# A change to a kernel

A Trainium2 kernel in raw Bass. Each change is traced through the code before it is run; then its result is given, and at the end why.

## The inputs

From the reference program:

~~~python
D_MODEL = 1024
BATCH = 1
SEQ = 256
DEPTH = 1
RW_HEAD_DIM = 64
RW_WIDTH = D_MODEL // 2
RW_HEADS = RW_WIDTH // RW_HEAD_DIM
RW_DECAY_RANK = 64
RW_ICLR_RANK = 64
RW_GATE_RANK = 128
RW_GN_EPS = 64e-5
RET_QK_DIM = 64
RET_QK_WIDTH = D_MODEL // 2
RET_HEADS = RET_QK_WIDTH // RET_QK_DIM
RET_V_DIM = 2 * RET_QK_DIM
RET_V_WIDTH = RET_HEADS * RET_V_DIM
RET_CHUNK = 128
ROPE_BASE = 10000.0
RET_GN_EPS = 1e-5
D_FF = 2816
CONV_WIDTH = 3
RMS_EPS = 1e-6
RW_SIZES = (RW_WIDTH, RW_WIDTH, RW_WIDTH, RW_DECAY_RANK, RW_ICLR_RANK, RW_GATE_RANK)
RET_SIZES = (RET_QK_WIDTH, RET_QK_WIDTH, RET_V_WIDTH, RET_V_WIDTH)
RW_COLS = sum(RW_SIZES)
RET_COLS = sum(RET_SIZES)
IN_SIZES = (RW_COLS, RET_COLS, D_MODEL, D_MODEL)
IN_COLS = sum(IN_SIZES)
DEPTH_2 = 2
N_A_LAYERS = DEPTH_2 // 2
N_B_LAYERS = DEPTH_2 - N_A_LAYERS
SSM_EXPAND = 2
D_INNER = SSM_EXPAND * D_MODEL
SSM_HEAD_DIM = 64
SSM_HEADS = D_INNER // SSM_HEAD_DIM
SSM_GROUPS = 4
SSM_HPG = SSM_HEADS // SSM_GROUPS
def setup_inputs(seed=0):
    out = dict(first_inputs(seed))
    for name, value in second_inputs(seed + 1).items():
        if name != "x":
            out[name + "_2"] = value
    return out
def setup_inputs(seed=0):
    import zlib
    import numpy as np
    out = dict(_drawn_inputs(seed))
    spreads = {}
    factors = {'rw_w2': 8.0,
     'rw_lnx_b': 8.0,
     'ffn_conv_b': 6.115,
     'ssm_conv_b_2': 3.968,
     'kv_norm_w_2': 8.0,
     'k_norm_w_2': 8.0,
     'attn_norm_w_2': 8.0,
     'q_norm_w_2': 8.0,
     'attn_sinks_2': 34.393,
     'ple_norm_w_2': 8.0}
    for name, (base, spread) in spreads.items():
        noise = np.random.default_rng([zlib.crc32(name.encode()), seed]).standard_normal(out[name].shape)
        drawn = base * np.exp(spread * noise) if base else spread * noise
        out[name] = jnp.asarray(drawn.astype(out[name].dtype))
    for name, factor in factors.items():
        out[name] = (out[name] * factor).astype(out[name].dtype)
    return out
~~~

## The kernel

This version passes the check below. Parts that the changes do not touch are left out, as marked.

~~~python
from contextlib import ExitStack
import numpy as np
import concourse.bass as bass
from concourse import mybir
F32 = mybir.dt.float32
F32R = mybir.dt.float32r
I32 = mybir.dt.int32
ALU = mybir.AluOpType
ACT = mybir.ActivationFunctionType
AX = mybir.AxisListType
P = 128
D = 1024
# ... lines 13 to 16 left out
def constants():
# ... lines 18 to 35 left out
    where, at = {}, 0
    for n, a in parts.items():
        where[n] = (at, a.shape[1])
        at += a.shape[1]
    return where, np.concatenate([np.asarray(a, np.float32) for a in parts.values()], axis=1)
# ... lines 41 to 111 left out
def build(nc, io, out, where, ncols):
    ctx = ExitStack()
    with ctx:
# ... lines 115 to 117 left out
        def sem(name):
            if name not in sems:
                sems[name] = ctx.enter_context(nc.semaphore(name))
            return sems[name]
        consts = sb("consts", [P, ncols])
# ... lines 123 to 129 left out
        masks = nc.alloc_sbuf_tensor_at("masks", [P, 4, P], F32R, offset=lora_at)
# ... lines 131 to 140 left out
        def const(name):
            a, n = where[name]
            return consts[:, a:a + n]
        ident = const("ident")
# ... lines 145 to 154 left out
        def sm(at, *shape):
            n = int(np.prod(shape))
            v = small[:, at:at + n]
            if len(shape) == 2:
                v = v.rearrange("p (a b) -> p a b", a=shape[0])
            if len(shape) == 3:
                v = v.rearrange("p (a b c) -> p a b c", a=shape[0], b=shape[1])
            return v
# ... lines 163 to 198 left out
        cbm = postw[:, :].rearrange("p (a b) -> p a b", a=2)
# ... lines 200 to 203 left out
        wT = ar(22528, 2, 8, P)
        eT2 = ar(24576, 2, 512)
# ... lines 206 to 222 left out
        aoT = two(9216, 11264, KT, T)
        ssq, rstd = sm(0, 4), sm(4, 4)
        mean, var, rs8 = sm(8, 2, 32), sm(72, 2, 32), sm(136, 2, 32)
        dtv, adt, acs = sm(200, 2, 32), sm(264, 2, 32), sm(328, 2, 32)
        tot, dte, eac = sm(392, 32), sm(424, 32), sm(456, 32)
        arow = sm(488, 32)
        dtT = lora[:, 1, 0:T]
        nacs = sm(136, 2, 32)
        ang, cosd, sind = sm(520, 4, 32), sm(648, 4, 64), sm(904, 4, 64)
        angn = sm(1160, 4, 32)
        posf = sm(1288, 4)
        fcol = sm(1292, 4)
        halfsq = sm(72, 2)
        rowsw = [ar(6672, D), ar(15360, D)]
        dump = ar(16400, D)
        om = sm(1296, 4)
        den, dsk = sm(1308, 12, 4), sm(1160, 12, 4)
        eps6 = sm(1364, 1)
        keep = sm(1308, 14)
        kwide = ar(21008, 2, 512)
        knorm = sm(72, 2, 8)
        kroot = sm(136, 2, 8)
        mx = sm(1366, 4, 4)
        nsinks = sm(1384, 16)
# ... lines 247 to 294 left out
        def full(eng, key):
            bank, n = use_of[key]
            eng.wait_ge(psum_full[bank], n)
            return PS[bank]
        def empty(ins, key):
            ins.then_inc(psum_emptied[use_of[key][0]], 1)
# ... lines 301 to 320 left out
        STEPS = [(g, n, hf) for g in range(4) for n in range(2) for hf in range(2)]
# ... lines 322 to 327 left out
        def _(pe):
            mm = pe.matmul
# ... lines 330 to 340 left out
            def mm3(out, a, b, start, stop):
                mm(out, a[0], b[0], start=start, stop=False)
                mm(out, a[0], b[1], start=False, stop=False)
                return mm(out, a[1], b[0], start=False, stop=stop)
# ... lines 345 to 521 left out
            for n in range(2):
# ... lines 523 to 540 left out
                for k in range(1, LEVELS):
# ... lines 542 to 551 left out
                    for q in range(2):
                        emptied(pe, ("t1", n, k, q))
                        for key, a, b, bank in ((("x", n, k, q), invT, t1, 2 * q), (("xt", n, k, q), t1, invT, 2 * q + 1)):
# ... lines 555 to 557 left out
                            for e in range(4):
                                hd = 4 * q + e
                                last = mm(ps[:, P * e:P * e + P], a[:, hd, :], b[:, hd, :], start=True, stop=True)
# ... lines 561 to 572 left out
                for p in range(4):
                    if n:
                        mm(ps[:, P * p:P * p + P], zr[:, p, n, 0:P], s0[:, p, :], start=True, stop=False)
                    for o in range(2):
                        hd = 2 * p + o
                        last = mm(ps[:, 64 * hd:64 * hd + 64], mats[:, hd, 2, :], vrow[:, n, 64 * hd:64 * hd + 64],
# ... lines 579 to 583 left out
                for hd in range(8):
                    last = mm(ps[:, 64 * hd:64 * hd + 64], invT[:, hd, :], rhs[:, 64 * hd:64 * hd + 64],
# ... lines 586 to 590 left out
                for p in range(4):
                    if n:
                        mm(ps[:, P * p:P * p + P], zr[:, p, n, P:2 * P], s0[:, p, :], start=True, stop=False)
                    for o in range(2):
                        hd = 2 * p + o
                        c = slice(64 * hd, 64 * hd + 64)
                        mm(ps[:, c], mats[:, hd, 3, :], vrow[:, n, c], start=(n == 0), stop=False)
                        last = mm(ps[:, c], mats[:, hd, 1, :], sa[:, c], start=False, stop=(n == 0 or o == 1))
                fill(last, ("y", n))
                if n == 0:
                    emptied(pe, ("kbT", 0), ("kbT", 1))
                    ps = take(pe, ("st",), 5)
                    for p in range(4):
                        c = slice(P * p, P * p + P)
                        mm(ps[:, c], krow[:, c], vrow[:, 0, c], start=True, stop=False)
                        last = mm(ps[:, c], brow[:, c], sa[:, c], start=False, stop=True)
                    fill(last, ("st",))
                dense(("y", n))
            def scores_of(n):
                for o in range(2):
                    r = slice(64 * o, 64 * o + 64)
                    ps = take(pe, ("s", n, o), 2 + o)
                    for p in range(4):
                        last = mm(ps[:, P * p:P * p + P], kTr[r, p, P * n:P * n + P], qT[r, p, P * n:P * n + P],
                                  start=True, stop=True)
                    fill(last, ("s", n, o))
            def outputs_of(n):
# ... lines 618 to 620 left out
                for g in range(2):
                    ps = take(pe, ("o", n, g), 4 + g)
                    for e in range(2):
                        p = 2 * g + e
                        if n:
                            mm(ps[:, 256 * e:256 * e + 256], qT[:, p, P:2 * P], rst[:, p, :], start=True, stop=False)
                        for o in range(2):
                            hd = 2 * p + o
                            last = mm(ps[:, 256 * e + P * o:256 * e + P * o + P], sT[:, hd, :],
# ... lines 630 to 632 left out
            for g in range(2):
                ps = take(pe, ("R", g), g)
                for e in range(2):
                    p = 2 * g + e
                    last = mm(ps[:, 256 * e:256 * e + 256], kr[:, 0, P * p:P * p + P], vr[:, 0, 256 * p:256 * p + 256],
# ... lines 638 to 709 left out
            for j in range(12):
# ... lines 711 to 724 left out
                if j == 9:
                    pe.wait_ge(sem("adt_ready"), 1)
                    ps = take(pe, ("ac",), 4)
                    for n in range(2):
                        mm(ps[:, 32 * n:32 * n + 32], const("incl"), adt[:, n, :], start=True, stop=True)
                    fill(mm(ps[:, 64:96], const("ones"), adt[:, 0, :], start=True, stop=True), ("ac",))
            def states(g):
                ps = take(pe, ("sst", g), 4 + g % 2)
                fill(mm(ps[:, :], bR[:, P * g:P * g + P], xdd[:, 512 * g:512 * g + 512], start=True, stop=True), ("sst", g))
# ... lines 734 to 745 stand in the diff
                ps = take(pe, ("yd", g, n), 6 + n)
                for e in range(8):
                    hd = 8 * g + e
                    last = mm(ps[:, 64 * e:64 * e + 64], wT[:, n, e, :], xd[:, n, 64 * hd:64 * hd + 64],
                              start=True, stop=True)
                fill(last, ("yd", g, n))
            def carried(g):
                emptied(pe, ("sst", g))
                ps = take(pe, ("yo", g), 6)
                fill(mm(ps[:, :], xbc[:, 20 + g, P:2 * P], ss0[:, g, :], start=True, stop=True), ("yo", g))
# ... lines 756 to 782 left out
            for n in range(2):
                ps = take(pe, ("cb", n), 6 + n)
                for g in range(4):
                    last = mm(ps[:, P * g:P * g + P], xbc[:, 16 + g, P * n:P * n + P], xbc[:, 20 + g, P * n:P * n + P],
                              start=True, stop=True)
                fill(last, ("cb", n))
            emptied(pe, ("bR",))
            pe.wait_ge(sem("xd_ready"), 2)
            states(0)
            states(1)
            z_piece(1, 1, 1)
            states(2)
            states(3)
            pe.wait_ge(sem("masks_ready"), 1)
            spread(0)
            z_piece(2, 0, 0)
            spread(1)
            pe.wait_ge(sem("xd_ready"), 3)
            GATES = [(j, half, i) for j in (2, 3) for half in range(2) for i in range(2)][1:]
            for z, (g, n, hf) in enumerate(STEPS):
                if z % 4 == 2 and g:
                    group_turns(g - 1, 0)
# ... lines 805 to 812 left out
                if hf:
# ... lines 814 to 889 left out
                turns(("aoT", i, q), bank, [ao[:, i, P * (4 * q + j):P * (4 * q + j) + P] for j in range(4)])
            def scores(z):
                n, u, o, gh = UNITS[z]
                r = slice(64 * o, 64 * o + 64)
                nh, w = (4, P) if n == 0 else (2, 2 * P)
                emptied(pe, ("aqT", 0, u), ("aqT", 1, u))
                ps = take(pe, ("as", z), 4 + z % 2)
                hidden = masks[:, 3, :] if n == 0 else masks[:, 2:4, :].rearrange("p a b -> p (a b)")
                mm(ps[:, :].rearrange("p (a b) -> p a b", a=nh), masks[:, 0, :],
                   hidden.unsqueeze(1).broadcast_to([P, nh, w]), start=True, stop=False)
                for e in range(nh):
                    last = mm(ps[:, w * e:w * e + w], aqT[r, u, nh * gh * n + e, P * n:P * n + P], akT[r, u, 0:w],
                              start=False, stop=(e == nh - 1))
                fill(last, ("as", z))
# ... lines 904 to 906 left out
            def values(z):
# ... lines 908 to 911 left out
                for e in range(nh):
                    for s in range(kt_):
                        last = mm(ps[:, 65 * e:65 * e + 65], aeT[:, z % 2, P * (kt_ * e + s):P * (kt_ * e + s) + P],
# ... lines 915 to 982 left out
        def _(sp):
# ... lines 984 to 988 left out
            for n, (name, w, r0, nk, c0, width) in enumerate(units):
                if n == LOADS:
                    sp.dma_start(consts[:, P:ncols], io["table"][:, P:ncols]).then_inc(sem("consts_landed"), 16)
# ... lines 992 to 1010 left out
        def _(pool):
# ... lines 1012 to 1033 left out
            for n in range(2):
                for k in range(1, LEVELS):
                    if k == 1:
                        pool.wait_ge(sem("mats_ready"), 8 * (n + 1))
                    for q in range(2):
# ... lines 1039 to 1042 left out
                        pool.tensor_tensor(lk[:, 4 * q:4 * q + 4, :], mats[:, 4 * q:4 * q + 4, 0, :],
                                           const(f"off{k}").unsqueeze(1).broadcast_to([P, 4, P]), ALU.mult) \
# ... lines 1045 to 1059 left out
            for g in range(4):
                for i in range(2):
                    part_of = xs[:, i, 512 * g:512 * g + 512].rearrange("p (a b) -> p a b", a=8)
                    pool.tensor_tensor(part_of, part_of, dsk_[:, 8 * g:8 * g + 8].unsqueeze(2).broadcast_to([P, 8, 64]),
# ... lines 1064 to 1069 left out
        def _(act):
            chain = [0]
            def link(ins):
                chain[0] += 1
                ins.then_inc(sem("act_chain"), 1)
                act.wait_ge(sem("act_chain"), chain[0])
            A = act.activation
            split_at = [1]
            def first_upper(half):
# ... lines 1079 to 1083 left out
                A(part(upper, PARTS, 0)[:, c], part(loaded, LOADS, 0)[:, c], ACT.Copy).then_inc(uppers, 1)
            def split_to(name, more=0):
                while split_at[0] <= min(index[name] + more + PARTS - 2, len(units) - 1):
# ... lines 1087 to 1089 left out
                    A(part(upper, PARTS, n), part(loaded, LOADS, n), ACT.Copy).then_inc(uppers, 1)
# ... lines 1091 to 1115 left out
            def row_sums(n, i):
# ... lines 1117 to 1124 left out
                A(rstd[:, i:i + 1], ssq[:, i:i + 1], ACT.Sqrt, scale=1.0 / D, bias=eps6).then_inc(sem("root"), 1)
            def first_sums(i):
# ... lines 1127 to 1129 left out
                A(halfsq[:, i:i + 1], ssq[:, 2 + i:3 + i], ACT.Identity, scale=1.0 / D, bias=eps6).then_inc(sem("sq_half"), 1)
            def other_sums(i):
# ... lines 1132 to 1135 left out
                A(rstd[:, i:i + 1], ssq[:, i:i + 1], ACT.Sqrt, scale=1.0 / D, bias=halfsq[:, i:i + 1]).then_inc(sem("root"), 1)
# ... lines 1137 to 1142 left out
            def post_first(key, n, i):
# ... lines 1144 to 1147 left out
                A(halfsq[:, i:i + 1], ssq[:, z:z + 1], ACT.Identity, scale=1.0 / D, bias=eps6).then_inc(sem("post_half"), 1)
# ... lines 1149 to 1164 left out
            def copy(dst, key, w=512, func=ACT.Copy, part_=P):
                ps = full(act, key)
                empty(A(dst, ps[0:part_, 0:w], func), key)
# ... lines 1168 to 1188 left out
            def dense_out(name, i):
                if name in ("rq", "rk"):
                    copy((qr if name == "rq" else kr)[:, i, :], (name, i))
                elif name[1] == "v":
                    f = int(name[2])
                    copy(vr[:, i, 512 * f:512 * f + 512], (name, i))
                elif name[1] == "g":
                    f = int(name[2])
                    copy(gr[:, i, 512 * f:512 * f + 512], (name, i), func=ACT.Silu)
                else:
                    f = int(name[2])
                    copy(sg[:, i, f // 2, 512 * (f % 2):512 * (f % 2) + 512], (name, i), func=ACT.Sigmoid)
            act.wait_ge(sem("keep_ready"), 1)
            for m, j in enumerate(RW):
                for c in (2 * j, 2 * j + 1):
                    ps = full(act, ("rw", c))
                    A(pr[:, c, 1:257], ps[:, 0:T], ACT.Identity, scale=keep[:, c:c + 1]).then_inc(sem("rw_kept"), 1)
# ... lines 1206 to 1210 left out
                if m == 2:
                    for q in range(2):
                        for name, dst in (("w", ld), ("a", av)):
                            ps = full(act, (name, q))
                            for e in range(2):
                                p = 2 * q + e
                                ins = A(dst[:, p, :], ps[:, T * e:T * e + T], ACT.Sigmoid, bias=pc(f"rw_{name}0", p))
                            empty(ins, (name, q))
                    for p in range(4):
                        act.wait_ge(sem("shifted"), 3 + p)
                        A(ex[:, p, :], pr[:, 4 + p, 1:257], ACT.Square, scale=pc("rw_k_k", p)).then_inc(sem("kk_squared"), 1)
                if m == 3:
# ... lines 1223 to 1225 left out
                    for p in range(4):
                        A(ex2[:, p, :], av[:, p, :], ACT.Identity, scale=pc("rw_k_a", p), bias=om[:, p:p + 1]) \
                            .then_inc(sem("ka"), 1)
                if m == 4:
                    for p in range(4):
                        copy(gT[:, p, :], ("g", p), T)
                    act.wait_ge(sem("knorm_ready"), 1)
                    A(kwide.rearrange("p i (a b) -> p i a b", a=8), kroot.unsqueeze(3).broadcast_to([P, 2, 8, 64]), ACT.Copy) \
                        .then_inc(sem("knorm_wide"), 1)
                if m == 6:
# ... lines 1236 to 1238 left out
                    A(ex3[:, :, :], cc[:, :, :], ACT.Exp, scale=K_DECAY).then_inc(sem("e_done"), 1)
                    full(act, ("ss",))
                    A(ex[:, :, :], ld[:, :, :], ACT.Exp, scale=K_DECAY).then_inc(sem("e_done"), 1)
                    act.wait_ge(sem("fcol_in"), 1)
                    A(fcol[:, :], fcol[:, :], ACT.Exp, scale=K_DECAY).then_inc(sem("f_done"), 1)
# ... lines 1244 to 1246 left out
            A(ex2[:, :, :], cc[:, :, :], ACT.Exp, scale=-K_DECAY).then_inc(sem("e_done"), 1)
            dense("values")
            for i in range(2):
                copy(vrow[:, i, :], ("vT", i))
            dense("decayed")
            copy(krow[:], ("kbT", 0))
            copy(brow[:], ("kbT", 1))
            for n in range(2):
                dense(("L", n), outs_behind=0)
                for k in range(1, LEVELS):
                    for q in range(2):
                        copy(t1[:, 4 * q:4 * q + 4, :], ("t1", n, k, q))
# ... lines 1259 to 1264 left out
                if n:
                    for dst, key in ((qT, "qT"), (kTr, "kTr")):
                        for i in range(2):
                            ps = full(act, (key, i))
                            empty(A(dst[:, :, P * i:P * i + P], ps[:, :].rearrange("p (a b) -> p a b", a=4), ACT.Copy),
                                  (key, i))
                copy(rhs[:], ("rhs", n))
                dense(("rhs", n))
                copy(sa[:], ("sa", n))
                dense(("sa", n))
                copy(yrow[:, n, :], ("y", n))
# ... lines 1276 to 1281 left out
            for n in range(2):
                for g in range(2):
                    copy(orow[:, n, 512 * g:512 * g + 512], ("o", n, g))
# ... lines 1285 to 1293 left out
            A(yrwT[0][:, :, :], yrw[:, :, :], ACT.Copy).then_inc(sem("yrwT_upper"), 1)
# ... lines 1295 to 1313 left out
            def act_upper(j):
                for c in range(2):
                    act.wait_ge(sem("act_product"), 2 * j + c + 1)
                    A(actT[0][:, 2 * j + c, :], acc[:, j % 2, c, :], ACT.Copy).then_inc(sem("actT_upper"), 1)
            for j in range(11):
                for c in range(4):
# ... lines 1320 to 1327 left out
                    A(acc[:, j % 2, c, :], ps[:, 0:T], ACT.Identity, bias=fcb(ch), scale=fcw(2, ch)) \
# ... lines 1329 to 1345 left out
            def z_gate(j):
                for i in range(2):
                    copy(zrow[:, i, 512 * j:512 * j + 512], ("z", j, i), func=ACT.Silu)
            z_gate(0)
            split_to("z0.1", 2)
            def z_tanh(j):
                for i in range(2):
                    ps = full(act, ("z", j, i))
                    A(zrow[:, i, 512 * j:512 * j + 512], ps[:, :], ACT.Tanh, scale=0.5).then_inc(sem("z_tanh"), 1)
            def x_rows(q):
                for i in range(2):
                    copy(xs[:, i, 512 * q:512 * q + 512], ("xsT", i, q))
            for c in range(24):
                if c % 2 == 1 and c < 23:
                    split_to(f"xbc{c // 2}", 2)
                ps = full(act, ("xbc", c))
                if c >= 4:
                    act.wait_ge(sem("xbc_ready"), c - 3)
                A(cacc[:, c % 4, :], ps[:, 0:T], ACT.Identity, bias=scb(c), scale=scw(3, c)).then_inc(sem("stap0"), 1)
                if c >= 1:
                    emptied(act, ("xbc", c - 1))
                    A(xbc[:, c - 1, :], cacc[:, (c - 1) % 4, :], ACT.Silu).then_inc(sem("xbc_ready"), 1)
                if c == 11:
                    copy(dtT[0:32, :], ("dtT",), T, part_=32)
                if c in (9, 13, 17, 22):
                    x_rows((c - 9) // 4)
                if c == 15:
                    act.wait_ge(sem("rowp_landed"), 96)
                    A(arow[:, :], alog, ACT.Exp)
                    act.wait_ge(sem("dt_in"), 1)
                    link(A(adt[:, :, :], adt[:, :, :], ACT.Exp))
                    A(adt[:, :, :], adt[:, :, :], ACT.Ln, bias=1.0).then_inc(sem("dt_log"), 1)
            emptied(act, ("xbc", 23))
            A(xbc[:, 23, :], cacc[:, 3, :], ACT.Silu).then_inc(sem("xbc_ready"), 1)
            act.wait_ge(sem("dte_in"), 1)
            A(dte[:, :], tot[:, :], ACT.Exp).then_inc(sem("dte_done"), 1)
# ... lines 1382 to 1389 stand in the diff
            z_gate(1)
            split_to("z1.1", 2)
            SPLIT = {2: "z3.1", 4: "so0", 7: "so1", 8: "so2", 11: "so3", 12: "so4", 15: "so5"}
            def group_squares(g, i):
                act.wait_ge(sem("yz_ready"), 2 * g + i + 1)
                A(xd[:, i, 512 * g:512 * g + 512], xs[:, i, 512 * g:512 * g + 512], ACT.Square,
                  accum_out=mean[:, i, g:g + 1]).then_inc(sem("yg_sq"), 1)
            def group_root(g):
                act.wait_ge(sem("yg_sq"), 2 * g + 2)
                A(var[:, :, g], mean[:, :, g], ACT.Sqrt, scale=1.0 / 512, bias=eps6).then_inc(sem("yg_root"), 1)
            def group_upper(g, i):
# ... lines 1401 to 1403 left out
                for j in range(4):
                    a = colat[("ssm_gnorm_w_2", 0)] + 4 * g + j
                    A(ygT[g % 2][0][:, j, P * i:P * i + P], ps[:, P * j:P * j + P], ACT.Identity,
                      scale=cols[:, a:a + 1]).then_inc(sem("yg_upper"), 1)
            def exps_of(z):
                g, n, hf = STEPS[z]
                ps = full(act, ("bc", z))
                if z >= 2:
                    act.wait_ge(sem("wT_ready"), z - 1)
                for e in range(4):
                    hd = 8 * g + 4 * hf + e
                    ins = A(eT2[:, z % 2, P * e:P * e + P], ps[:, P * e:P * e + P], ACT.Exp, bias=nacs[:, n, hd:hd + 1])
                empty(ins, ("bc", z))
            exps_of(0)
            for z, (g, n, hf) in enumerate(STEPS):
                if z < 15:
                    exps_of(z + 1)
                if z == 4:
                    z_tanh(2)
                if z in SPLIT:
                    split_to(SPLIT[z], -1)
                if z % 4 == 0 and g:
                    group_squares(g - 1, 0)
                if z % 4 == 1 and g:
# ... lines 1428 to 1441 left out
            def embedding_upper(m):
                ps = full(act, ("pT", m))
                A(pT[0][:, :, :], ps[:, :].rearrange("p (a b) -> p a b", a=2), ACT.Copy).then_inc(sem("operand_uppers"), 1)
# ... lines 1445 to 1490 left out
            for i in range(2):
                head_squares(asq[:, i, 512:768], ("kv", i), 256)
                ps = full(act, ("kv", i))
                A(vv[:, i, :, 0:64], ps[:, 256:512].rearrange("p (a b) -> p a b", a=4), ACT.Copy).then_inc(sem("v_rows"), 1)
# ... lines 1495 to 1501 left out
            empty(A(akT[:, :, :], ps[:, :].rearrange("p (a b) -> p a b", a=2), ACT.Copy), ("akT",))
# ... lines 1503 to 1506 left out
            def queries(u):
                for i in range(2):
                    ps = full(act, ("aqT", i, u))
                    empty(A(aqT[:, u, :, P * i:P * i + P], ps[:, :].rearrange("p (a b) -> p a b", a=4), ACT.Copy),
                          ("aqT", i, u))
            def gates(u):
                for i in range(2):
                    copy(ag[:, i, 512 * u:512 * u + 512], ("ain", 2 + u, i), func=ACT.Silu)
            def exps(z):
# ... lines 1516 to 1519 left out
                for e in range(HEADS[z]):
                    ins = A(asb[:, z % 2, w * e:w * e + w], ps[:, w * e:w * e + w], ACT.Exp, bias=mx[:, z % 2, e:e + 1],
                            scale=rs8[:, n, hd + e:hd + e + 1])
                empty(ins, ("as", z))
                A(dsk[:, z, 0:HEADS[z]], dsk[:, z, 0:HEADS[z]], ACT.Exp).then_inc(sem("sink_exp"), 1)
# ... lines 1525 to 1528 left out
            for z in range(12):
# ... lines 1530 to 1551 left out
                copy(aeT[:, z % 2, :], ("eT", z))
# ... lines 1553 to 1571 left out
        def _(ve):
            chain = [0]
            def link(ins):
                chain[0] += 1
                ins.then_inc(sem("ve_chain"), 1)
                ve.wait_ge(sem("ve_chain"), chain[0])
            TT, TS, STT = ve.tensor_tensor, ve.tensor_scalar, ve.scalar_tensor_tensor
            mul, add, sub, mx_ = ALU.mult, ALU.add, ALU.subtract, ALU.max
            def bc(a, *shape):
                return a.broadcast_to(list(shape))
            def four(ps, a=4):
                return ps[:, :].rearrange("p (a b) -> p a b", a=a)
            split_at, xl, lowered = [1], [0], [0]
            def first_lower(half):
                ve.wait_ge(uppers, half + 1)
                c = slice(1024 * half, 1024 * half + 1024)
                TT(part(lower, LOADS, 0)[:, c], part(loaded, LOADS, 0)[:, c], part(upper, PARTS, 0).bitcast(F32)[:, c], sub) \
                    .then_inc(lowers, 1)
            def split_to(name, more=0):
                while split_at[0] <= min(index[name] + more + PARTS - 2, len(units) - 1):
                    n = split_at[0]
                    ve.wait_ge(uppers, n + 2)
                    TT(part(lower, LOADS, n), part(loaded, LOADS, n), part(upper, PARTS, n).bitcast(F32), sub) \
# ... lines 1595 to 1621 left out
            def scale(n, i, x, w, r0=0):
# ... lines 1623 to 1640 left out
            def columns_lower(n, x, w, i, first=0, last=4):
                for key, _, k0, m in pieces(n, i)[first:last]:
# ... lines 1643 to 1645 left out
                    for k in range(m):
                        c = (slice(None), k0 + k, slice(P * i, P * i + P))
                        STT(out=x[1][c], in0=ps[:, P * k:P * k + P], scalar=pc(w, k0 + k), in1=x[0][c].bitcast(F32),
                            op0=mul, op1=sub).then_inc(sem("xT_lower_ready" if x is xT else "xT2_lower_ready"), 1)
# ... lines 1650 to 1660 left out
            def post_join(key, m, i):
# ... lines 1662 to 1664 left out
                STT(out=h[:, i, :], in0=tmph[:, i, :], scalar=rstd[:, 2 + i:3 + i], in1=h[:, i, :], op0=mul, op1=add)                     .then_inc(sem("h_ready"), 1)
# ... lines 1666 to 1706 left out
            def angles():
# ... lines 1708 to 1713 left out
                TS(angn[:, :, :], angn[:, :, :], magic, None, sub).then_inc(sem("turns_counted"), 1)
            def angles_left():
# ... lines 1716 to 1725 left out
                TS(angn[:, :, :], angn[:, :, :], 3.1415925, -3.1415925, ALU.min, mx_).then_inc(sem("angles"), 1)
# ... lines 1727 to 1801 left out
            incl = const("incl")
# ... lines 1803 to 1830 left out
            def centre(x, sq, i, w, eps, c0=0):
# ... lines 1832 to 1837 left out
                TS(var[:, i, c], var[:, i, c], 1.0 / w, eps, mul, add).then_inc(sem("gn_var"), 1)
# ... lines 1839 to 1842 left out
            for n in range(2):
# ... lines 1844 to 1856 left out
                TT(invT[:, :, :], mats[:, :, 0, :], bc(const("off0").unsqueeze(1), P, 8, P), mul).then_inc(sem("inv_masked"), 1)
                emptied(ve, ("L", n, 0), ("L", n, 1))
                ve.wait_ge(sem("inv_masked"), n + 1)
                TT(inv[:, :, :], inv[:, :, :], bc(ident.unsqueeze(1), P, 8, P), add).then_inc(sem("inv_halves"), 1)
                ve.wait_ge(sem("inv_halves"), n + 1)
                TT(invT[:, :, :], invT[:, :, :], bc(ident.unsqueeze(1), P, 8, P), add).then_inc(sem("inv_start"), 1)
                dense(("L", n))
                ve.wait_ge(sem("inv_start"), n + 1)
                for k in range(1, LEVELS):
                    for q in range(2):
                        for key, dst in ((("x", n, k, q), inv), (("xt", n, k, q), invT)):
# ... lines 1868 to 1872 left out
                            empty(TT(d, d, four(ps), add), key)
# ... lines 1874 to 1891 left out
                if n == 0:
                    ps = full(ve, ("st",))
                    empty(TT(s0[:, :, :], four(ps), bc(const("blk").unsqueeze(1), P, 4, P), mul), ("st",))
                    emptied(ve, ("st",))
                    ve.wait_ge(sem("f_done"), 1)
                    for p in range(4):
                        ins = TS(s0[:, p, :], s0[:, p, :], fcol[:, p:p + 1], None, mul)
# ... lines 1899 to 1905 left out
            def rope_products(x, n, tab, t1_, t2_):
                TT(t1_, x, bc(cosd[:, tab, :].unsqueeze(1), P, n, 64), mul)
                TT(t2_[:, :, 0:32], x[:, :, 32:64], bc(sind[:, tab, 0:32].unsqueeze(1), P, n, 32), mul)
                return TT(t2_[:, :, 32:64], x[:, :, 0:32], bc(sind[:, tab, 32:64].unsqueeze(1), P, n, 32), mul)
            for g in range(2):
                ps = full(ve, ("R", g))
                empty(TT(rst[:, 2 * g:2 * g + 2, :], four(ps, 2), bc(const("blkret").unsqueeze(1), P, 2, 256), mul),
                      ("R", g))
            dense("R")
            for n in range(2):
                for o in range(2):
# ... lines 1917 to 1920 left out
                    for p in range(4):
                        hd = 2 * p + o
                        ins = STT(out=sT[:, hd, :], in0=ps[:, P * p:P * p + P], scalar=float(GAMMA[hd] ** -128.0),
                                  in1=incl, op0=mul, op1=mul)
# ... lines 1925 to 1931 left out
            for i in range(2):
                TT(x[:, i, :, :], x[:, i, :, :], bc(rs8[:, i, 8:16].unsqueeze(2), P, 8, 64), mul).then_inc(sem("y_rows"), 1)
            def output_norm(i):
# ... lines 1935 to 1939 left out
                link(TT(x[:, i, :, :], x[:, i, :, :], bc(rs8[:, i, 0:8].unsqueeze(2), P, 8, P), mul))
# ... lines 1941 to 1945 left out
            for i in range(2):
                ps = full(ve, ("yT", i))
                for p in range(4):
                    ins = TS(yrw[:, p, P * i:P * i + P], ps[:, P * p:P * p + P], pc("rw_lnx_w", p), pc("rw_lnx_b", p),
# ... lines 1950 to 1958 left out
            TT(yrwT[1][:, :, :], yrw[:, :, :], yrwT[0][:, :, :].bitcast(F32), sub).then_inc(sem("yrwT_ready"), 1)
# ... lines 1960 to 1996 left out
            def weighed_angles():
                ve.wait_ge(sem("rowp_landed"), 96)
                for tabs, w in ((slice(0, 2), kn_), (slice(2, 4), qn)):
                    n2 = slice(2, 4)
                    link(TT(cosd[:, tabs, :], cosd[:, n2, :], bc(w.unsqueeze(1), P, 2, 64), mul))
                    link(TT(sind[:, tabs, 0:32], sind[:, n2, 0:32], bc(w[:, 32:64].unsqueeze(1), P, 2, 32), mul))
                    link(TT(sind[:, tabs, 32:64], sind[:, n2, 32:64], bc(w[:, 0:32].unsqueeze(1), P, 2, 32), mul))
            weighed_angles()
            def act_lower(j):
                for c in range(2):
                    ve.wait_ge(sem("actT_upper"), 2 * j + c + 1)
                    TT(actT[1][:, 2 * j + c, :], acc[:, j % 2, c, :], actT[0][:, 2 * j + c, :].bitcast(F32), sub) \
                        .then_inc(sem("act_ready"), 1)
            for j in range(11):
                b = j % 2
                for c in range(4):
# ... lines 2013 to 2019 left out
                    for tap in (1, 0):
                        sft = 2 - tap
                        a = acc[:, b, c, sft:T]
                        ins = STT(out=a, in0=ps[:, 0:T - sft], scalar=fcw(tap, ch), in1=a, op0=mul, op1=add)
# ... lines 2024 to 2041 left out
            split_to("z0.0")
            ve.wait_ge(sem("h_ready"), 4)
            row_scale(2, 1, rowsw[1])
            lower_rows(2, 1, xT)
            split_to("z0.1")
            split_to("z0.1", 1)
            ve.tensor_copy(masks[:, 0, :], ident).then_inc(sem("mask_parts"), 1)
            TS(masks[:, 1, :], const("incl"), 1.0, 2.0 ** 100, sub, mul).then_inc(sem("mask_parts"), 1)
            TS(masks[:, 2, :], const("strict"), 1.0, 2.0 ** 100, sub, mul).then_inc(sem("mask_parts"), 1)
            TS(masks[:, 3, :], const("strict"), -(2.0 ** 100), None, mul).then_inc(sem("mask_parts"), 1)
            ve.wait_ge(sem("mask_parts"), 4)
            ve.nop().then_inc(sem("masks_ready"), 1)
            split_to("z0.1", 2)
            def step_sizes():
                ps = full(ve, ("dt",))
                ve.wait_ge(sem("rowp_landed"), 96)
                d2 = ps[:, 0:T].rearrange("p (a b) -> p a b", a=2)[:, :, 0:32]
                empty(TT(dtv[:, :, :], d2, bc(dtb.unsqueeze(1), P, 2, 32), add), ("dt",))
                emptied(ve, ("dt",))
                link(TS(acs[:, :, :], dtv[:, :, :], -1.0, None, mul))
                TT(adt[:, :, :], dtv[:, :, :], acs[:, :, :], ALU.min).then_inc(sem("dt_in"), 1)
                link(TS(dtv[:, :, :], dtv[:, :, :], 0.0, None, mx_))
            def step_logs():
                ve.wait_ge(sem("dt_log"), 1)
                link(TT(dtv[:, :, :], dtv[:, :, :], adt[:, :, :], add))
                link(TS(arow, arow, -1.0, None, mul))
                TT(adt[:, :, :], dtv[:, :, :], bc(arow.unsqueeze(1), P, 2, 32), mul).then_inc(sem("adt_ready"), 1)
            def step_sums():
                ps = full(ve, ("ac",))
                v = ps[:, 0:64].rearrange("p (a b) -> p a b", a=2)
                link(ve.tensor_copy(acs[:, :, :], v))
                link(TS(nacs[:, :, :], v, -1.0, None, mul))
                empty(TT(tot, ps[:, 64:96], acs[:, 0, :], sub), ("ac",))
                emptied(ve, ("ac",))
                ve.nop().then_inc(sem("dte_in"), 1)
            for c in range(24):
                if c % 2 == 1 and c < 23:
                    split_to(f"xbc{c // 2}", 2)
                ps = full(ve, ("xbc", c))
                ve.wait_ge(sem("stap0"), c + 1)
                for sft in (1, 2, 3):
                    a = cacc[:, c % 4, sft:T]
                    ins = STT(out=a, in0=ps[:, 0:T - sft], scalar=scw(3 - sft, c), in1=a, op0=mul, op1=add)
# ... lines 2085 to 2094 left out
            def step_rows(i):
                emptied(ve, *[("xsT", i, q) for q in range(4)])
                TT(hv(xd[:, i, :]), hv(xs[:, i, :]), bc(dtv[:, i, :].unsqueeze(2), P, 32, 64), mul) \
                    .then_inc(sem("xd_ready"), 1)
            step_rows(0)
            ve.wait_ge(sem("dte_done"), 2)
            ve.wait_ge(sem("xd_ready"), 1)
            TT(hv(xdd[:]), hv(xd[:, 0, :]), bc(dte.unsqueeze(2), P, 32, 64), mul).then_inc(sem("xd_ready"), 1)
# ... lines 2103 to 2108 stand in the diff
            split_to("z1.1", 2)
            SPLIT = {2: "z3.1", 4: "so0", 7: "so1", 8: "so2", 11: "so3", 12: "so4", 15: "so5"}
            def weigh(z):
                g, n, hf = STEPS[z]
# ... lines 2113 to 2120 stand in the diff
                if g < 2:
                    ins = TT(xs[:, i, c], xs[:, i, c], zrow[:, i, c], mul)
                else:
                    ins = STT(out=xs[:, i, c], in0=xs[:, i, c], scalar=0.5, in1=zrow[:, i, c], op0=mul, op1=mul)
                ins.then_inc(sem("yz_ready"), 1)
            def gate_rows(j):
                for i in range(2):
# ... lines 2128 to 2130 left out
                    empty(STT(out=zrow[:, i, c], in0=zrow[:, i, c], scalar=1.0, in1=ps[:, :], op0=add, op1=mul), ("z", j, i))
# ... lines 2132 to 2137 left out
            def scale_carried(g):
                e8 = lambda a: a.rearrange("p (a b) -> p a b", a=8)
                ps = full(ve, ("yo", g))
                empty(TT(e8(xdd[:, 512 * g:512 * g + 512]), e8(ps[:, :]),
                         bc(eac[:, 8 * g:8 * g + 8].unsqueeze(2), P, 8, 64), mul), ("yo", g))
# ... lines 2143 to 2146 left out
            def group_scale(g):
                ve.wait_ge(sem("yg_root"), g + 1)
                link(ve.reciprocal(var[:, :, g], var[:, :, g]))
                for i in range(2):
                    c = slice(512 * g, 512 * g + 512)
                    TS(xs[:, i, c], xs[:, i, c], var[:, i, g:g + 1], None, mul).then_inc(sem("yg_rows"), 1)
            def group_lower(g, i):
                ve.wait_ge(sem("yg_upper"), 8 * g + 4 * i + 4)
                ps = full(ve, ("gT", g, i))
                for j in range(4):
                    a = colat[("ssm_gnorm_w_2", 0)] + 4 * g + j
                    c = (slice(None), j, slice(P * i, P * i + P))
                    ins = STT(out=ygT[g % 2][1][c], in0=ps[:, P * j:P * j + P], scalar=cols[:, a:a + 1],
                              in1=ygT[g % 2][0][c].bitcast(F32), op0=mul, op1=sub)
# ... lines 2161 to 2164 left out
            for z, (g, n, hf) in enumerate(STEPS):
# ... lines 2166 to 2194 left out
            def embedding_lower(m):
# ... lines 2196 to 2198 left out
                empty(TT(pT[1][:, :, :], four(ps, 2), pT[0][:, :, :].bitcast(F32), sub), ("pT", m))
# ... lines 2200 to 2208 left out
            def embed(m):
# ... lines 2210 to 2217 left out
                scale(n, 0, xT, *w)
# ... lines 2219 to 2221 left out
                scale(n, 1, xT, *w)
# ... lines 2223 to 2247 left out
            scale(4, 0, xT, "attn_norm_w_2")
# ... lines 2249 to 2254 left out
            scale(4, 1, xT, "attn_norm_w_2")
# ... lines 2256 to 2258 left out
            def head_sums(sq, heads_, count, done, scale_):
# ... lines 2260 to 2263 left out
                TS(var[:, :, heads_], var[:, :, heads_], scale_ / 64, scale_ * 1e-6, mul, add).then_inc(sem("hn_in"), 1)
# ... lines 2265 to 2267 left out
            def key_rows():
                ve.wait_ge(sem("v_rows"), 2)
                for i in range(2):
                    ps = full(ve, ("kv", i))
                    empty(TT(heads(kvr[:, i, 0:256], 4), heads(ps[:, 0:256], 4),
                             bc(rs8[:, i, 16:20].unsqueeze(2), P, 4, 64), mul), ("kv", i))
# ... lines 2274 to 2392 left out
def kernel(**inputs):
# ... lines 2394 to 2396 left out
    where, table = constants()
# ... lines 2398 to 2406 left out
~~~

## The check

Each version is built for the chip and then run in the instruction-level simulator with its race detector on. The run must end, and the outputs must be finite and agree with the reference within bounds. A version can fail by a data race, a semaphore race, a deadlock, NaN or inf, wrong values, a read of memory that it has not written, or a refusal by the build. The simulator fills memory that was never written with NaN and refuses most reads of bytes that still belong to an earlier tile.

## Change 1, to the kernel above

~~~diff
--- before.py
+++ after.py
@@ -734,12 +734,10 @@
             def spread(z):
                 g, n, hf = STEPS[z]
                 ps = take(pe, ("bc", z), 4 + z % 2)
-                mm(ps[:, :].rearrange("p (a b) -> p a b", a=4), masks[:, 0, :],
-                   masks[:, 1, :].unsqueeze(1).broadcast_to([P, 4, P]), start=True, stop=False)
                 for e in range(4):
                     hd = 8 * g + 4 * hf + e
                     last = mm(ps[:, P * e:P * e + P], adt[:, n, hd:hd + 1].to_broadcast([P, P]), const("incl"),
-                              start=False, stop=(e == 3))
+                              start=True, stop=True)
                 fill(last, ("bc", z))
             def diagonal(g, n):
                 pe.wait_ge(sem("wT_ready"), 4 * g + 2 * n + 2)
@@ -1382,8 +1380,6 @@
             A(eac[:, :], acs[:, 1, :], ACT.Exp).then_inc(sem("dte_done"), 1)
             copy(bR[:], ("bR",))
             split_to("xbc11", 2)
-            for n in range(2):
-                copy(cbm[:, n, :], ("cb", n))
             split_to("z1.0", 2)
             for g in range(4):
                 copy(ss0[:, g, :], ("sst", g))
@@ -2103,6 +2099,11 @@
             split_to("xbc11", 2)
             step_rows(1)
             split_to("z1.0", 2)
+            for n in range(2):
+                ps = full(ve, ("cb", n))
+                ins = TT(cbm[:, n, :].rearrange("p (a b) -> p a b", a=4), four(ps),
+                         bc(const("incl").unsqueeze(1), P, 4, P), mul)
+                empty(ins, ("cb", n))
             for g in range(4):
                 full(ve, ("sst", g))
             emptied(ve, ("cb", 0), ("cb", 1))
@@ -2113,8 +2114,9 @@
                 emptied(ve, ("bc", z))
                 if g:
                     full(ve, ("yd", g - 1, n))
-                TT(wT[:, n, 4 * hf:4 * hf + 4, :], eT2[:, z % 2, :].rearrange("p (a b) -> p a b", a=4),
-                   bc(cbm[:, n, P * g:P * g + P].unsqueeze(1), P, 4, P), mul).then_inc(sem("wT_ready"), 1)
+                STT(out=wT[:, n, 4 * hf:4 * hf + 4, :], in0=eT2[:, z % 2, :].rearrange("p (a b) -> p a b", a=4), scalar=1.0,
+                    in1=bc(cbm[:, n, P * g:P * g + P].unsqueeze(1), P, 4, P), op0=ALU.min, op1=mul) \
+                    .then_inc(sem("wT_ready"), 1)
             def gated(g, i):
                 c = slice(512 * g, 512 * g + 512)
                 emptied(ve, ("z", g, i))
~~~

### Trace

1. The diff, hunk by hunk.
- `spread(z)`: the mask matmul (`masks[:, 0, :]` against `masks[:, 1, :]`) goes. The four `adt` by `incl` matmuls into bank `4 + z % 2` become `start=True, stop=True`.
- ACT: the two `copy(cbm[:, n, :], ("cb", n))` go. They drained banks 6 and 7.
- DVE: after `split_to("z1.0", 2)`, a TT writes `cbm[:, n, :]` from `four(ps)` times `incl`, with `empty(ins, ("cb", n))`.
- `weigh`: TT becomes STT, `min` with 1.0, then `mul` by `cbm`, still incrementing `wT_ready`.

2. PSUM flags in `spread`. Each matmul writes 128 fp32 columns: `e`=0 writes 0..127, `e`=3 writes 384..511, together one 2 KiB bank. Could the second `start=True` damage the first result? In the Trainium skill's PSUM page the flag clears written-bits over the whole bank and leaves data alone, and lost bits harm only a group that still accumulates. No quarter receives a second matmul, so every quarter keeps its value. `fill(last, ...)` signals on the fourth matmul, and matmuls complete in program order.

3. Orientation of the mask. The removed term put `masks[p, t]` at partition p, column t, and `masks[:, 1, :]` is `(incl - 1) * 2^100`: zero where `incl[p, t]` is 1, hugely negative elsewhere. The new TT multiplies `cb` by the same `incl[p, t]`. `cb` is `mm(ps[...], xbc[:, 16 + g, ...], xbc[:, 20 + g, ...])`, with source step on partitions and output step on columns. `wT[:, n, e, :]` is later the stationary operand, so its partition is again the source step. Both masks select the same entries, so no transposition slipped in.

4. Kept entries. PSUM column t holds the running sum of `adt` through t; the bias `nacs[:, n, hd:hd + 1]` subtracts the sum through p. `adt` is dt times the negated `arow`, so for p ≤ t the exponent is at most 0 up to rounding. `min(…, 1.0)` changes nothing there beyond a last-bit excess on the diagonal.

5. Masked entries. For t < p the exponent is minus a sum of negatives, hence positive, possibly past 88, where fp32 exp is +inf. Does inf times 0 produce NaN? The STT computes `in0 min 1.0` first: min(inf, 1) = 1, then 1 × `cbm` = 1 × 0 = 0. The order `op0=ALU.min, op1=mul` stops the NaN. What remains is that `eT2` itself may hold inf between ACT and DVE. The check names finite outputs; the step-size bias and `alog` values are not printed, so whether any exponent passes 88 is not decidable. This stays as a residual risk, since only `weigh` among the printed lines reads `eT2` in this phase.

6. Legality of the new DVE instructions. TT: out `cbm[:, n, :]` is [P, 512] viewed as [P, 4, 128]; in0 `four(ps)` is [P, 4, 128] in PSUM; in1 is `const("incl")` broadcast to [P, 4, 128] in SBUF. That is one PSUM input, within the one-PSUM-tensor limit. STT: out [P, 4, 128], in0 [P, 4, 128], in1 `cbm[:, n, P*g:P*g+P]` broadcast to [P, 4, 128], all SBUF and starting at partition 0, immediate scalar. `bc` and `STT` are defined at the top of the DVE block. `incl` in `consts` is read by DVE before this, as in `TS(masks[:, 1, :], const("incl"), ...)`.

7. Ordering of `cbm`. Reads in `weigh` are on the writing engine, and queue order alone does not make a read after write safe. Retained `emptied(ve, ("cb", 0), ("cb", 1))` stands between them and waits for the increments that `empty(ins, ("cb", n))` attaches to the TTs themselves. The wait covers both n=0 (bank 6) and n=1 (bank 7).

8. Semaphore counts. Formerly ACT gave one increment of `psum_emptied[6]` and one of `psum_emptied[7]`; now DVE gives one each. Each use of a bank begins with `take`, which is keyed to the earlier drain (its body is left out), so two uses do not have increments outstanding together. `full(ve, ("cb", n))` precedes each read, so PE's writes are complete and no bank collision arises. PE next writes these banks for `("yd", 0, n)` through `take`, after the drain.

9. What earlier tenant does `cbm` overwrite? It is a view of `postw`. The printed lines do not show every `postw` reader. Any reader, on DVE or elsewhere, would be in left-out lines.

10. Deadlock. DVE now drains `cb` after `split_to("z1.0", 2)`, while ACT drained before its own. Could PE need banks 6 or 7 before ACT can finish that split? PE: `cb` 0 and 1, `emptied(bR)`, `xd_ready` ≥ 2, `states(0)`, `states(1)`, `z_piece(1, 1, 1)`. ACT's `copy(bR[:], ("bR",))` is ahead of the split. `xd_ready` reaches 2 at the `xdd` TT, ahead of DVE's split. `states` use banks 4 and 5. The piece after them is the last of `z1.1`, so the earlier `z1.0` pieces should precede `cb` in the left-out part. The split then finds its slots consumed, and the `cb` TTs follow.

11. Later waits. `states(2)` needs `ss0` group 0 copied by ACT, which no longer depends on `cb`. DVE `full(ve, ("sst", g))` for g up to 3 follows the `cb` TTs, so PE can never be held by an undrained `cb` that DVE postpones behind `sst`. `spread(0)` takes bank 4 after `sst` 2 is copied; `spread(1)` takes bank 5 after `sst` 3. At z=15, `exps_of` still waits `wT_ready` ≥ 14, and `weigh` increments once per step, giving 16 as before.

12. Waits lost with the removed blocks. The ACT copies carried only `full(act, ("cb", n))`. ACT then writes `ss0` and `eT2`. `eT2` at z=0 is guarded by `full(act, ("bc", 0))`, and PE issues that fill after `cb`, after all `states` and after `xd_ready` 2, so the missing wait is implied. The removed mask matmul had `masks_ready`; that PE wait stays and also serves the later attention reads of masks 0, 2 and 3.

13. Weighing. No certain fault appears. The riskiest new access is `weigh` reading possibly infinite `eT2` values, closed by `op0=ALU.min` with `scalar=1.0` before the multiplication; the new `cbm` write is closed by `emptied(ve, ("cb", 0), ("cb", 1))`. Remaining doubts are an intermediate inf being counted as a failure and the unseen split pacing. The forecast is a pass.

Verdict before the run: it passes the check (chance of passing: 76 in 100).

### Result

The version produced NaN or inf.

~~~text
NonfiniteError: dt.float32@bank4_set:[[512, 128], [1, 128]]_acted has 1449 nonfinite elements, 8.843994140625%
~~~

## Trying a fix

Step 5 found it, and step 13 dismissed it. `exps_of` on bank 4 writes 128 by 128 = 16384 values per head; 1449 nonfinite ones are the message's 8.84%. The positive exponent must be clamped before `ACT.Exp`, since `weigh` comes after it.

~~~diff
--- before.py
+++ after.py
@@ -1409,6 +1409,8 @@
                 for e in range(4):
                     hd = 8 * g + 4 * hf + e
-                    ins = A(eT2[:, z % 2, P * e:P * e + P], ps[:, P * e:P * e + P], ACT.Exp, bias=nacs[:, n, hd:hd + 1])
-                empty(ins, ("bc", z))
+                    ins = A(eT2[:, z % 2, P * e:P * e + P], ps[:, P * e:P * e + P], ACT.Relu, scale=-1.0,
+                            bias=acs[:, n, hd:hd + 1])
+                link(ins)
+                empty(A(eT2[:, z % 2, :], eT2[:, z % 2, :], ACT.Exp, scale=-1.0), ("bc", z))
             exps_of(0)
             for z, (g, n, hf) in enumerate(STEPS):
~~~

`Relu` of `acs` minus the sum is never negative, so the negated `Exp` stays near or below 1 and kept entries retain their value. `link` orders the four writes before the in-place read, and one increment still releases the bank and `eT2`. The new risks are an unseen later writer of `acs`, the unseen dtype of `eT2`, and a race on `cbm` that the first fault hid. A pass is likely. Chance of passing: 82 in 100.

The patched version passed the check.

The run confirms that clamping before `ACT.Exp` removes the nonfinite result; the patched version was not run on a chip. The patch cures the fault and keeps the change. It gives up the direct read of the bank by Exp: four `Relu` passes and a wait on `act_chain` come first, and the bank is released only after the Exp. `op0=ALU.min` in `weigh` now guards rounding alone, so that line could probably be simplified; this was not run.

## Why change 1 failed

The rule comes from the message: a nonfinite activation result already fails, whatever is done with it afterwards. Before the change the mask matmul added about -2^100 to the masked entries in PSUM, so Exp gave 0 there.

On a chip (not run) the code's min and zero factor would turn +inf into 0, so only the checker objects. The ScalarE page says that exp overflows far positive, but gives no value for a large finite input.

The trace in hindsight. The forecast was wrong at step 5, and step 13 repeated it. Step 5 kept the inf in `eT2` as a residual risk, but read the check as naming only finite outputs and forecast a pass on the strength of the clamp in the next reader. The check's list of failures says "NaN or inf" without limiting it to outputs.

Step 5 also called the size undecidable. The exact inputs are not printed, but two lines pointed to overflow: the removed `2.0 ** 100` mask, which sat before the Exp, and the new clamp at `scalar=1.0`, which has no use on kept entries beyond rounding, as step 4 found. Up to 127 steps are summed, so an average near 0.7 per step already passes 88 in the corner. The nonfinite count would fit lags of about 75 and more at a uniform rate (53·54/2 = 1431).

Steps 3 and 6 hold: the mask orientation is right and the operands are legal. The patched version keeps both, along with the `incl` factor in `cbm`.

To carry over. When a mask moves from before an exponential to after it, bound the exponent on the masked entries before the exponential, unless it is known to stay below overflow; a later min or zero factor does not help under a check that rejects nonfinite intermediates.
